# Start of the expert pipeline reordered: early bias, activation and weight transposes for the first experts, one semaphore merged, fewer halved chunk loads

A Trainium2 kernel in raw Bass, reviewed for correctness before it was run.

## The reference

~~~python
import jax, jax.numpy as jnp
from jax import lax
import numpy as np
D_MODEL = 1024
BATCH = 1
SEQ = 256
DEPTH = 1
CHUNK = 64
Q_BLOCK = 128
EPS = 1e-6
D_ATTN = D_MODEL // 2
HEAD_DIM = 64
N_HEADS = D_ATTN // HEAD_DIM
N_IDX_HEADS = 4
IDX_DIM = 64
TOPK_MAX = 256
D_POOL = D_MODEL // 2
POOL_WINDOWS = (2, 4, 8, 16)
N_POOL_GROUPS = len(POOL_WINDOWS)
POOL_GROUP_DIM = D_POOL // N_POOL_GROUPS
N_BRANCH = 2
N_EXPERTS = 32
TOP_K_EXPERTS = 4
D_EXPERT = D_MODEL
SWIGLU_LIMIT = 7.0
SWIGLU_ALPHA = 1.702
_WIDTHS = (D_ATTN, D_ATTN, D_ATTN, N_IDX_HEADS * IDX_DIM, IDX_DIM, N_IDX_HEADS, D_POOL, N_BRANCH * D_MODEL)
D_IN_PROJ = sum(_WIDTHS)
SPLIT_OFFSETS = tuple(int(v) for v in np.cumsum(_WIDTHS)[:-1])
kernel_name = "hybrid_dsa_pool_moe_block"
def _rmsnorm(x, g):
    xf = x.astype(jnp.float32)
    xf = xf * lax.rsqrt(jnp.mean(xf * xf, axis=-1, keepdims=True) + EPS)
    return (xf * g.astype(jnp.float32)).astype(x.dtype)
def _gather_rows(kb, ib):
    return kb[ib]
def _dsa_attention(q, k, v, iq, ik, iw, q_norm_g, k_norm_g):
    B_, S_ = q.shape[0], q.shape[1]
    L = S_
    topk = min(TOPK_MAX, L // 4)
    n_blocks = S_ // Q_BLOCK
    q = _rmsnorm(q, q_norm_g)
    k = _rmsnorm(k, k_norm_g)
    scale = HEAD_DIM ** -0.5
    idx_scale = IDX_DIM ** -0.5
    iw = iw.astype(jnp.float32) * (N_IDX_HEADS ** -0.5)
    key_pos = jnp.arange(S_)
    def to_blocks(a):
        return jnp.swapaxes(a.reshape((B_, n_blocks, Q_BLOCK) + a.shape[2:]), 0, 1)
    def one_block(args):
        qb, iqb, iwb, blk = args
        t = blk * Q_BLOCK + jnp.arange(Q_BLOCK)
        limit = (t // CHUNK + 1) * CHUNK
        admissible = key_pos[None, :] < limit[:, None]
        dots = jnp.einsum('bthd,bsd->bths', iqb, ik).astype(jnp.float32) * idx_scale
        score = jnp.einsum('bths,bth->bts', jax.nn.relu(dots), iwb)
        score = jnp.where(admissible[None], score, -jnp.inf)
        _, sel = lax.top_k(score, topk)
        valid = sel < limit[None, :, None]
        ksel = jax.vmap(_gather_rows)(k, sel)
        vsel = jax.vmap(_gather_rows)(v, sel)
        logits = jnp.einsum('bthd,btkhd->bhtk', qb, ksel).astype(jnp.float32) * scale
        logits = jnp.where(valid[:, None], logits, -jnp.inf)
        p = jax.nn.softmax(logits, axis=-1)
        return jnp.einsum('bhtk,btkhd->bthd', p.astype(vsel.dtype), vsel)
    out = lax.map(one_block, (to_blocks(q), to_blocks(iq), to_blocks(iw), jnp.arange(n_blocks)))
    out = jnp.swapaxes(out, 0, 1).reshape(B_, S_, N_HEADS * HEAD_DIM)
    return out
def _pool_mixer(u, pool_w, pool_b, pool_scale):
    B_, S_, _ = u.shape
    uf = u.astype(jnp.float32)
    csum = jnp.concatenate([jnp.zeros((B_, 1, D_POOL), jnp.float32), jnp.cumsum(uf, axis=1)], axis=1)
    t = jnp.arange(S_)
    groups = []
    for g, w in enumerate(POOL_WINDOWS):
        sl = slice(g * POOL_GROUP_DIM, (g + 1) * POOL_GROUP_DIM)
        lo = jnp.maximum(t + 1 - w, 0)
        cnt = (t + 1 - lo).astype(jnp.float32)
        c = csum[:, :, sl]
        mean = (c[:, 1:] - jnp.take(c, lo, axis=1)) / cnt[None, :, None]
        groups.append(mean - uf[:, :, sl])
    y = jnp.stack(groups, axis=2).astype(u.dtype)
    y = jnp.einsum('bsgc,gcd->bsgd', y, pool_w).reshape(B_, S_, D_POOL)
    return (y + pool_b) * pool_scale
def _moe(h, router_w, router_b, w1, b1, w2, b2):
    B_, S_, D_ = h.shape
    tok = h.reshape(-1, D_)
    logits = (tok @ router_w).astype(jnp.float32) + router_b.astype(jnp.float32)
    topv, topi = lax.top_k(logits, TOP_K_EXPERTS)
    topw = jax.nn.softmax(topv, axis=-1)
    combine = jnp.sum(jax.nn.one_hot(topi, N_EXPERTS, dtype=jnp.float32) * topw[..., None], axis=1)
    out = jnp.zeros(tok.shape, jnp.float32)
    for e in range(N_EXPERTS):
        gu = tok @ w1[e] + b1[e]
        gate = jnp.minimum(gu[:, :D_EXPERT], SWIGLU_LIMIT)
        lin = jnp.clip(gu[:, D_EXPERT:], -SWIGLU_LIMIT, SWIGLU_LIMIT)
        act = (lin + 1) * gate * jax.nn.sigmoid(SWIGLU_ALPHA * gate)
        out = out + combine[:, e:e + 1] * (act @ w2[e] + b2[e])
    return out.reshape(B_, S_, D_).astype(h.dtype)
def setup_inputs(seed: int = 0) -> dict:
    key = jax.random.key(seed)
    ks = jax.random.split(key, 20)
    f32 = jnp.float32
    nrm = lambda k, shape, s: jax.random.normal(k, shape, f32) * s
    return {
        "x": nrm(ks[0], (BATCH, SEQ, D_MODEL), 1.0),
        "attn_norm_g": 1.0 + nrm(ks[1], (DEPTH, D_MODEL), 0.05),
        "w_in": nrm(ks[2], (DEPTH, D_MODEL, D_IN_PROJ), D_MODEL ** -0.5),
        "q_norm_g": 1.0 + nrm(ks[3], (DEPTH, HEAD_DIM), 0.05),
        "k_norm_g": 1.0 + nrm(ks[4], (DEPTH, HEAD_DIM), 0.05),
        "pool_w": nrm(ks[5], (DEPTH, N_POOL_GROUPS, POOL_GROUP_DIM, POOL_GROUP_DIM), POOL_GROUP_DIM ** -0.5),
        "pool_b": nrm(ks[6], (DEPTH, D_POOL), 0.02),
        "pool_scale": 1.0 + nrm(ks[7], (DEPTH, D_POOL), 0.05),
        "w_branch_attn": nrm(ks[8], (DEPTH, D_ATTN, D_MODEL), D_ATTN ** -0.5),
        "w_branch_pool": nrm(ks[9], (DEPTH, D_POOL, D_MODEL), D_POOL ** -0.5),
        "w_out": nrm(ks[10], (DEPTH, D_MODEL, D_MODEL), D_MODEL ** -0.5),
        "ffn_norm_g": 1.0 + nrm(ks[11], (DEPTH, D_MODEL), 0.05),
        "router_w": nrm(ks[12], (DEPTH, D_MODEL, N_EXPERTS), D_MODEL ** -0.5),
        "router_b": nrm(ks[13], (DEPTH, N_EXPERTS), 0.01),
        "expert_w1": nrm(ks[14], (DEPTH, N_EXPERTS, D_MODEL, 2 * D_EXPERT), D_MODEL ** -0.5),
        "expert_b1": nrm(ks[15], (DEPTH, N_EXPERTS, 2 * D_EXPERT), 0.02),
        "expert_w2": nrm(ks[16], (DEPTH, N_EXPERTS, D_EXPERT, D_MODEL), D_EXPERT ** -0.5),
        "expert_b2": nrm(ks[17], (DEPTH, N_EXPERTS, D_MODEL), 0.02),
    }
def reference(x, attn_norm_g, w_in, q_norm_g, k_norm_g, pool_w, pool_b, pool_scale,
              w_branch_attn, w_branch_pool, w_out, ffn_norm_g, router_w, router_b,
              expert_w1, expert_b1, expert_w2, expert_b2):
    B_, S_, _ = x.shape
    for l in range(DEPTH):
        h = _rmsnorm(x, attn_norm_g[l])
        proj = h @ w_in[l]
        q, k, v, iq, ik, iw, u, gates = jnp.split(proj, SPLIT_OFFSETS, axis=-1)
        q = q.reshape(B_, S_, N_HEADS, HEAD_DIM)
        k = k.reshape(B_, S_, N_HEADS, HEAD_DIM)
        v = v.reshape(B_, S_, N_HEADS, HEAD_DIM)
        iq = iq.reshape(B_, S_, N_IDX_HEADS, IDX_DIM)
        y_attn = _dsa_attention(q, k, v, iq, ik, iw, q_norm_g[l], k_norm_g[l])
        y_pool = _pool_mixer(u, pool_w[l], pool_b[l], pool_scale[l])
        g_attn, g_pool = jnp.split(jax.nn.sigmoid(gates.astype(jnp.float32)), N_BRANCH, axis=-1)
        merged = g_attn * (y_attn @ w_branch_attn[l]) + g_pool * (y_pool @ w_branch_pool[l])
        x = x + merged.astype(x.dtype) @ w_out[l]
        h2 = _rmsnorm(x, ffn_norm_g[l])
        x = x + _moe(h2, router_w[l], router_b[l], expert_w1[l], expert_b1[l], expert_w2[l], expert_b2[l])
    return x
_drawn_inputs = setup_inputs
def setup_inputs(seed=0):
    import zlib
    import numpy as np
    out = dict(_drawn_inputs(seed))
    spreads = {}
    factors = {'q_norm_g': 4.13, 'k_norm_g': 3.072, 'expert_b1': 5.503, 'expert_b2': 6.362}
    for name, (base, spread) in spreads.items():
        noise = np.random.default_rng([zlib.crc32(name.encode()), seed]).standard_normal(out[name].shape)
        drawn = base * np.exp(spread * noise) if base else spread * noise
        out[name] = __import__('jax').numpy.asarray(drawn.astype(out[name].dtype))
    for name, factor in factors.items():
        out[name] = (out[name] * factor).astype(out[name].dtype)
    return out
~~~

## The kernel before

This version passed the check below.

Parts that the change does not touch are left out, as marked.

~~~python
from contextlib import ExitStack
import concourse.bass as bass
from concourse import mybir
F32 = mybir.dt.float32
I32 = mybir.dt.int32
ALU = mybir.AluOpType
ACT = mybir.ActivationFunctionType
AX_X = mybir.AxisListType.X
P = 128
BANK = 512
EPS = 1e-6
CHUNK = 64
TOPK_MAX = 256
POOL_WINDOWS = (2, 4, 8, 16)
SWIGLU_LIMIT = 7.0
SWIGLU_ALPHA = 1.702
TOP_EXPERTS = 4
NOT_SELECTED = -1.0e30
INADMISSIBLE = -1.0e38
TAKEN = -3.0e38
SLOTS = 64
FIRST_SLOTS = 64
def block_kernel(nc, x, attn_norm_g, w_in, q_norm_g, k_norm_g, pool_w, pool_b, pool_scale,
                 w_branch_attn, w_branch_pool, w_out, ffn_norm_g, router_w, router_b,
                 expert_w1, expert_b1, expert_w2, expert_b2, out):
    _, T, D = x.shape
    HD = q_norm_g.shape[1]
    DA = w_branch_attn.shape[1]
    H = DA // HD
    G = len(POOL_WINDOWS)
    E = router_w.shape[2]
    FE = expert_w2.shape[2]
    IH, ID = 4, 64
    TT = T // P
    KD = D // P
    KA = DA // P
    TOPK = min(TOPK_MAX, T // 4)
    KEYS = [P * (tt + 1) for tt in range(TT)]
    KEY_AT = [0, KEYS[0]]
    KEYS_ALL = sum(KEYS)
    COL_IQ = 3 * DA
    COL_IK = COL_IQ + IH * ID
    COL_IW = COL_IK + ID
    COL_U = COL_IW + IH
    COL_G = COL_U + DA
    W_IDX = COL_U - COL_IQ
# ... lines 47 to 49 left out
    B_WA, B_WP, B_WO = B_G0 + 4, B_G0 + 5, B_G0 + 6
    N_BLOCKS = B_WO + 2
    POSITIONS = 6
    RING = 10
    EXTRA = RING
    CHUNK_N = 4096
    W1_ROWS, W2_ROWS = CHUNK_N // (2 * FE), CHUNK_N // D
    W1_CHUNKS, W2_CHUNKS = KD // W1_ROWS, KD // W2_ROWS
    CHUNKS = E * (W1_CHUNKS + W2_CHUNKS)
    SLOT_ORDER = (5, 4, 6, 7, 0, 1, 2, 3, 8, EXTRA, 9)
    BLOCK_PLACE = (9, 5, 6, 7, 0, 8)
    S0 = 1
    PAIRS = ((6, 7), (0, 1), (2, 3), (8, 9), (4, 5))
    EXTRA_LAST = 20
    HALVED = (9, 11, 12, 13, 14, 15, 16, 17, 18, 20)
    with ExitStack() as ctx:
        def sb(name, shape, dt=F32):
            return ctx.enter_context(nc.sbuf_tensor(name, shape, dt))
        def sem(name):
            return ctx.enter_context(nc.semaphore(name))
        ring = sb("ring", [P, RING, CHUNK_N])
        def scratch(slot, at, size):
            flat = ring[:, :, :].rearrange("p s n -> p (s n)")
            base = S0 * CHUNK_N + slot * 2048 + at
            return flat[:, base:base + size]
        hT = scratch(0, 0, KD * T).rearrange("p (k t) -> p k t", k=KD)
        kn = scratch(1, 0, TT * DA).rearrange("p (a n) -> p a n", a=TT)
# ... lines 77 to 144 left out
        bank = [ctx.enter_context(nc.psum_tensor(f"bank{i}", [P, BANK], F32)) for i in range(8)]
# ... lines 146 to 153 left out
        HALVES, THIRDS = ((0, 2), (2, 4)), ((0, 2), (2, 3), (3, 4))
        TAIL = {(E - 2, 1): HALVES, (E - 1, 0): HALVES, (E - 1, 1): THIRDS}
        tail_parts = [(e, c, i) for (e, c), parts in TAIL.items() for i in range(len(parts))]
        part_in = [sem(f"part_in{i}") for i in range(len(tail_parts))]
        def tail_in(e, c, i):
            return part_in[tail_parts.index((e, c, i))]
        chunk_used, half_used = sem("chunk_used"), sem("half_used")
        first_gathered, first_hT = sem("first_gathered"), sem("first_hT")
        names = """gain_in idx_late consts inv_ok ident_ok vec_row_ok vec_ps vec_ok x_ss x_rms x_inv inv_diag inv_ps inv_row xT_ps hT_dve hT_act
            idx_ps ik_sb iw_ps idx_sb iw_sb k_ps q_ps kq_sq kq_ss kq_rms kq_norm dots_ps relu_ok mask_ok v_ps v_sb kT_ps kT_sb qT_ps qT_sb logit_ps masked negmax prob_ok uT_ps uT_sb
            gate_ps gate_in gate_sb prob_share probT_ps probT_sb attn_ps attnT_sb diff_ok
            pooled_ps pooled_sb branch_ps merge_ok out_ps x1_ok x1_rms
            x1T_ps x1T_act x1T_dve rw_ok groups_ps groups_sb logits2_ps rt_top rt_exp rt_ok weight_ok weightT_sb first_pick place_ps
            most_ok result_dve result_act stored bias_ok""".split()
        s = {n: sem(n) for n in names}
        dve_step, act_step, pool_step = sem("dve_step"), sem("act_step"), sem("pool_step")
        pick_ok, gathered, hTe_ok, gemm1, gate_ok, sig_ok, half_ok, glu_ok = (
            sem(n) for n in "pick_ok gathered hTe_ok gemm1 gate_ok sig_ok half_ok glu_ok".split())
        put_ok, put_ps, put_sb, actT_ps, actT_sb, gemm2, out_ok, lin_ok, rows_ok, rowsT_ps = (
            sem(n) for n in "put_ok put_ps put_sb actT_ps actT_sb gemm2 out_ok lin_ok rows_ok rowsT_ps".split())
        acc_done = sem("acc_done")
        f_w, f_pick, f_ps, f_hT, f_g1, f_gate, f_sig, f_lin, f_half, f_glu, f_actT, f_actTs, f_g2, f_out, f_ids, f_rows, f_rowsT = (
            sem("f_" + n) for n in "w pick ps hT g1 gate sig lin half glu actT actTs g2 out ids rows rowsT".split())
        block = ctx.enter_context(nc.Block())
        class Chain:
            def __init__(self, eng, step):
                self.eng, self.step, self.n = eng, step, 0
            def link(self, ins):
                self.n += 1
                ins.then_inc(self.step, 1)
                self.eng.wait_ge(self.step, self.n)
        def at_block(i):
            return ring[:, BLOCK_PLACE[i % POSITIONS], :]
# ... lines 187 to 204 left out
        PROB_JOBS = [[(0, 4 * j + i, 0) for i in range(4)] for j in range(2)] + [
            [(1, 2 * j + i // 2, i % 2) for i in range(4)] for j in range(4)]
        PROB_AT = {u: BANK * j + P * i for j, job in enumerate(PROB_JOBS) for i, u in enumerate(job)}
        GATE_BANK = [2, 3, 4, 5]
# ... lines 209 to 215 left out
        TURN = 5
        W1_WIDE, W2_WIDE = TURN + 1, TURN
        PAIRED = range(w1_chunk(W1_WIDE, 0), w1_chunk(E - 1, 0))
        APART = [w2_chunk(e, 0) // 2 for e in range(2 * TURN - 1, E - 2, TURN)]
# ... lines 220 to 248 left out
        TURN_CHUNKS = TURN * (W1_CHUNKS + W2_CHUNKS)
# ... lines 250 to 261 left out
        def w2_wide(e):
            return expert_w2[0][bass.ds(e, 1), :, :].rearrange("a (p k) n -> p (a k n)", p=P)
        def every(ap, step, j):
            at = j // step * step * P
            return ap[:, at:at + step * P].rearrange("p (n k) -> p k n", k=step)[:, j % step, :]
        def pairs(ap, h):
            return ap[:, :].rearrange("p (n k) -> p n k", k=KD)[:, :, KD // 2 * h:KD // 2 * (h + 1)]
        PASSES = -(-(T - FIRST_SLOTS) // SLOTS)
        PASS_DMAS = W1_CHUNKS + W2_CHUNKS
# ... lines 271 to 532 left out
        def _(act):
# ... lines 534 to 591 left out
            for tt in range(TT):
                act.wait_ge(s["kT_ps"], tt + 1)
                nc.scalar.copy(kT[:, :, tt * P:(tt + 1) * P], bank[tt][:, :].rearrange("p (k t) -> p k t", k=KA)).then_inc(s["kT_sb"], 1)
            for tt in range(TT):
                act.wait_ge(s["v_ps"], tt + 1)
                nc.scalar.activation(v[:, tt, :], bank[2 + tt][:, :], ACT.Copy, scale=inv_rms(tt)).then_inc(s["v_sb"], 1)
            for b in range(2):
                act.wait_ge(s["uT_ps"], b + 1)
                nc.scalar.copy(uT[:, 2 * b:2 * b + 2, :], bank[6 + b][:, :].rearrange("p (g t) -> p g t", g=2)).then_inc(s["uT_sb"], 1)
            for tt in range(TT):
                act.wait_ge(s["negmax"], tt + 1)
# ... lines 603 to 609 left out
            def probT_out(j):
                act.wait_ge(s["probT_ps"], j + 1)
                nc.scalar.copy(probsT[:, j * BANK:(j + 1) * BANK], bank[6 + j % 2][:, :]).then_inc(s["probT_sb"], 1)
            sigmoid(0, 0)
            sigmoid(0, 1)
# ... lines 615 to 642 left out
            for b in range(2):
                act.wait_ge(s["x1T_ps"], b + 1)
                nc.scalar.copy(x1T[:, b, :, :], bank[4 + b][:, :].rearrange("p (k t) -> p k t", k=4)).then_inc(s["x1T_act"], 1)
            act.wait_ge(s["x1_ok"], 3)
            square_sum(1, 0, BANK, part1)
# ... lines 648 to 650 left out
            chain.link(nc.scalar.activation(more1, more1, ACT.Identity, bias=part1, scale=1.0 / D))
            act.wait_ge(s["x1T_ps"], 3)
            nc.scalar.copy(x1T[:, 2, :, :], bank[4][:, :].rearrange("p (k t) -> p k t", k=4)).then_inc(s["x1T_act"], 1)
            act.wait_ge(s["x1_ok"], 5)
            square_sum(1, 3 * BANK // 2, BANK // 2, rms1)
            nc.scalar.activation(rms1, rms1, ACT.Sqrt, bias=more1, scale=1.0 / D).then_inc(s["x1_rms"], 1)
            for tt in range(TT):
                act.wait_ge(s["rt_top"], tt + 1)
                nc.scalar.activation(rexp[:, tt, :], logit[:, tt, :], ACT.Exp, bias=rsum[:, tt, 0:1]).then_inc(s["rt_exp"], 1)
            chain.link(nc.scalar.activation(stats[:, 0, 0:1], eps[:, 0:1], ACT.Sigmoid))
            def sigmoid_gate(e):
                act.wait_ge(gate_ok, e + 1)
                nc.scalar.activation(sig_e, gate_e, ACT.Sigmoid, scale=SWIGLU_ALPHA).then_inc(sig_ok, 1)
            def rows_out(e):
                act.wait_ge(gathered, e)
                nc.scalar.copy(rows_e, ps_gather[:, :]).then_inc(rows_ok, 1)
            def actT_out(e, wide):
                act.wait_ge(actT_ps, e + 1)
                if wide:
                    copy_act_wide(actT_e, ps_gate).then_inc(actT_sb, 1)
                else:
                    nc.scalar.copy(actT_e, ps_gate[:, :]).then_inc(actT_sb, 1)
            def putT_out(e):
                act.wait_ge(put_ps, e + 1)
                nc.scalar.copy(putT[:, :], ps_out[:, 0:T]).then_inc(put_sb, 1)
            def out_out(e):
                act.wait_ge(gemm2, e + 1)
                act.wait_ge(glu_ok, e + 2)
                nc.scalar.copy(out_e, ps_out[:, :]).then_inc(out_ok, 1)
            sigmoid_gate(0)
            act.wait_ge(put_ps, 1)
            nc.scalar.copy(weightT, ps_out[:, T:2 * T]).then_inc(s["weightT_sb"], 1)
            putT_out(0)
            rows_out(1)
            actT_out(0, False)
            def expert(e, wide):
                sigmoid_gate(e + 1)
                rows_out(e + 2)
                out_out(e)
                actT_out(e + 1, wide)
                putT_out(e + 1)
            for e in range(TURN):
                expert(e, e + 1 >= W2_WIDE)
            with act.Fori(0, (E - 2) // TURN - 1) as i:
                for j in range(TURN):
                    expert(i * TURN + TURN + j, True)
            for h in range(2):
                act.wait_ge(gate_ok, E + h)
                nc.scalar.activation(pairs(sig_e, h), pairs(gate_e, h), ACT.Sigmoid, scale=SWIGLU_ALPHA).then_inc(sig_ok, 1)
            act.wait_ge(put_ps, E)
            nc.scalar.copy(putT_last, ps_gather[:, 0:T]).then_inc(put_sb, 1)
            for h in range(2):
                act.wait_ge(actT_ps, E + h)
                copy_act_wide(actT_last, (ps_gate, ps_lin)[h], slice(2 * h, 2 * h + 2)).then_inc(actT_sb, 1)
            out_out(E - 2)
            act.wait_ge(gemm2, E)
            nc.scalar.copy(out_last, ps_gather[:, :]).then_inc(out_ok, 1)
            act.wait_ge(s["most_ok"], 1)
            most_reg = act.value_load(most_i[0:1, 0:1], min_val=0, max_val=T)
            with act.If(most_reg > FIRST_SLOTS):
                with act.Fori(0, PASSES * E) as n:
                    act.wait_ge(f_ps, n + 1)
                    nc.scalar.copy(putT[:, :], ps_out[:, 0:T])
                    nc.scalar.copy(rows_e, ps_gather[:, :]).then_inc(f_rows, 1)
                    act.wait_ge(f_gate, n + 1)
                    nc.scalar.activation(sig_e, gate_e, ACT.Sigmoid, scale=SWIGLU_ALPHA).then_inc(f_sig, 1)
                    act.wait_ge(f_actT, n + 1)
                    nc.scalar.copy(actT_e, ps_gate[:, :]).then_inc(f_actTs, 1)
                    act.wait_ge(f_g2, n + 1)
                    nc.scalar.copy(out_e, ps_out[:, :]).then_inc(f_out, 1)
                act.wait_ge(acc_done, 2 * TT * (PASSES * E + 1))
            for tt, j in enumerate((1, 2)):
                act.wait_ge(acc_done, j + 1)
                nc.scalar.copy(xs[:, tt, (1 - tt) * BANK:(2 - tt) * BANK], acc[j][:, :]).then_inc(s["result_act"], 1)
            for tt in range(TT):
                cols = slice((1 - tt) * BANK, (2 - tt) * BANK)
# ... lines 727 to 729 left out
        def _(dve):
            chain = Chain(dve, dve_step)
            nc.vector.memset(eps[:, :], EPS).then_inc(s["vec_ok"], 1)
            dve.wait_ge(s["vec_ps"], 1)
            nc.vector.tensor_copy(vecs[:, V_G1:V_PB], ps_out[:, V_G1:V_PB]).then_inc(s["vec_ok"], 1)
            gain = vecs[:, V_G1:V_G1 + KD].rearrange("p (k a) -> p k a", a=1).to_broadcast([P, KD, P])
            dve.wait_ge(s["vec_ok"], 2)
# ... lines 737 to 740 left out
            def invert_rms(tt):
                dve.wait_ge(s["x_rms"], tt + 1)
                chain.link(nc.vector.reciprocal(inv_rms(tt), inv_rms(tt)))
                nc.vector.tensor_scalar(weight[:, tt, :], ident[:, :], inv_rms(tt), None, ALU.mult).then_inc(s["inv_diag"], 1)
            scale_xT(0, 0)
            scale_xT(0, 1)
# ... lines 747 to 750 left out
            for tt in range(TT):
                nc.vector.tensor_scalar(inv_dot(tt), inv_rms(tt), ID ** -0.5, None, ALU.mult).then_inc(s["x_inv"], 1)
                nc.vector.tensor_scalar(inv_iw(tt), inv_rms(tt), IH ** -0.5, None, ALU.mult).then_inc(s["x_inv"], 1)
                nc.vector.tensor_scalar(eps_heads(tt), stats[:, 0, tt:tt + 1], EPS / D, EPS * EPS, ALU.mult, ALU.add).then_inc(s["x_inv"], 1)
            dve.wait_ge(s["inv_ps"], 1)
            nc.vector.tensor_copy(inv_row, bank[7][:, 0:T]).then_inc(s["inv_row"], 1)
            chain.link(nc.vector.tensor_reduce(mod_e[:, :], ident[:, :].rearrange("p (q e) -> p e q", q=4), AX_X, ALU.add))
            build_bias_pick(0).then_inc(s["bias_ok"], 1)
            dve.wait_ge(s["consts"], 2 + G)
            nc.vector.reciprocal(inv_count[:, :, :], inv_count[:, :, :]).then_inc(s["inv_ok"], 1)
            def norm_heads(n, src, dst):
                dve.wait_ge(s["kq_sq"], n + 1)
                nc.vector.tensor_reduce(head_ss[:, n, :], heads(squares), AX_X, ALU.add).then_inc(s["kq_ss"], 1)
                dve.wait_ge(s["kq_rms"], n + 1)
                chain.link(nc.vector.reciprocal(head_ss[:, n, :], head_ss[:, n, :]))
# ... lines 766 to 827 left out
            gain = vecs[:, V_G2:V_G2 + KD].rearrange("p (k a) -> p k a", a=1).to_broadcast([P, KD, E])
            nc.vector.tensor_tensor(rw[:, :, :], rw[:, :, :], gain, ALU.mult).then_inc(s["rw_ok"], 1)
            gate_in(2)
            attn_out(0)
# ... lines 832 to 837 left out
            for j in range(KD // 2):
# ... lines 839 to 844 left out
                chain.link(nc.vector.tensor_tensor(g_p, p_ps, g_p, ALU.mult))
                nc.vector.tensor_tensor(mergedT[:, two, :], mergedT[:, two, :], g_p, ALU.add).then_inc(s["merge_ok"], 1)
            def add_out(n, tt, cols, ps):
                dve.wait_ge(s["out_ps"], n)
                nc.vector.tensor_tensor(xs[:, tt, cols], xs[:, tt, cols], ps, ALU.add).then_inc(s["x1_ok"], 1)
            def choose(tt):
                rstd = inv_x1(tt)
                dve.wait_ge(s["x1_rms"], tt + 1)
                chain.link(nc.vector.reciprocal(rstd, rstd))
                dve.wait_ge(s["logits2_ps"], tt + 1)
                logits = (bank[7][:, 2 * P:2 * P + E], bank[2][:, 0:E])[tt]
                chain.link(nc.vector.scalar_tensor_tensor(out=logit[:, tt, :], in0=logits, scalar=rstd, in1=rb[:, :], op0=ALU.mult, op1=ALU.add))
                chain.link(nc.vector.max(rt8[:, tt, :], logit[:, tt, :]))
                chain.link(nc.vector.memset(rt8[:, tt, TOP_EXPERTS:8], TAKEN))
                chain.link(nc.vector.match_replace(out=chosen[:, tt, :], in_to_replace=rt8[:, tt, :],
                                                   in_values=logit[:, tt, :], imm_value=TAKEN))
                nc.vector.tensor_scalar(chosen[:, tt, :], chosen[:, tt, :], TAKEN / 2, None, ALU.is_lt).then_inc(s["rt_ok"], 1)
                nc.vector.tensor_scalar(rsum[:, tt, 0:1], rt8[:, tt, 0:1], -1.0, None, ALU.mult).then_inc(s["rt_top"], 1)
            def weigh(tt):
                dve.wait_ge(s["rt_exp"], tt + 1)
                chain.link(nc.vector.tensor_tensor(rexp[:, tt, :], rexp[:, tt, :], chosen[:, tt, :], ALU.mult))
                chain.link(nc.vector.tensor_reduce(rsum[:, tt, 1:2], rexp[:, tt, :], AX_X, ALU.add))
                chain.link(nc.vector.reciprocal(rsum[:, tt, 2:3], rsum[:, tt, 1:2]))
                share = rexp[:, tt, :].rearrange("p (a e) -> p a e", a=1).to_broadcast([P, 4, E])
                nc.vector.tensor_scalar(weight[:, tt, :].rearrange("p (a e) -> p a e", a=4), share, rsum[:, tt, 2:3], None,
                                        ALU.mult).then_inc(s["weight_ok"], 1)
            def locate(tt):
                dve.wait_ge(s["place_ps"], tt + 1)
                chain.link(nc.vector.scalar_tensor_tensor(out=place[:, tt, :], in0=ps_out[:, tt * E:(tt + 1) * E], scalar=1.0,
                                                          in1=chosen[:, tt, :], op0=ALU.add, op1=ALU.mult))
                nc.vector.tensor_scalar(pick[:, tt, :], slot_id[:, 0:SLOTS], place[:, tt, 0:1], inv_x1(tt),
                                        ALU.is_equal, ALU.mult).then_inc(s["first_pick"], 1)
            add_out(1, 0, slice(0, BANK), bank[0][:, :])
            add_out(2, 0, slice(BANK, D), bank[1][:, :])
            add_out(3, 1, slice(0, BANK), bank[2][:, :])
            add_out(4, 1, slice(BANK, BANK + BANK // 2), bank[3][:, 0:BANK // 2])
            dve.wait_ge(s["groups_ps"], 1)
            nc.vector.tensor_copy(weight[:, 0, :], bank[7][:, 0:P]).then_inc(s["groups_sb"], 1)
            choose(0)
            locate(0)
            dve.wait_ge(s["x1T_ps"], 4)
            nc.vector.tensor_copy(x1T[:, 3, 0:2, :], bank[5][:, 0:BANK // 2].rearrange("p (k t) -> p k t", k=2)).then_inc(s["x1T_dve"], 1)
            add_out(5, 1, slice(BANK + BANK // 2, D), bank[0][:, 0:BANK // 2])
            dve.wait_ge(s["x1T_ps"], 5)
            nc.vector.tensor_copy(x1T[:, 3, 2:4, :], bank[1][:, 0:BANK // 2].rearrange("p (k t) -> p k t", k=2)).then_inc(s["x1T_dve"], 1)
            choose(1)
            locate(1)
            weigh(0)
            def rows_in(e, gain_at):
                dve.wait_ge(rowsT_ps, e + 1)
                rowsT_out(gain_at).then_inc(hTe_ok, 1)
            def by_rows(ap):
                return ap.rearrange("p (k n) -> p n k", k=KD)
            def glu(e, wide):
                dve.wait_ge(gemm1, e + 1)
                nc.vector.tensor_scalar(gate_e, ps_gate[:, :], SWIGLU_LIMIT, None, ALU.min).then_inc(gate_ok, 1)
                nc.vector.tensor_scalar(lin_e, ps_lin[:, :], SWIGLU_LIMIT, -SWIGLU_LIMIT, ALU.min, ALU.max).then_inc(lin_ok, 1)
                dve.wait_ge(gate_ok, e + 1)
                dve.wait_ge(lin_ok, e + 1)
                nc.vector.scalar_tensor_tensor(out=lin_e, in0=lin_e, scalar=1.0, in1=gate_e, op0=ALU.add,
                                               op1=ALU.mult).then_inc(half_ok, 1)
                dve.wait_ge(half_ok, e + 1)
                dve.wait_ge(sig_ok, e + 1)
                if wide:
                    lin, sig = (ap.rearrange("p (n k) -> p n k", k=KD) for ap in (lin_e, sig_e))
                    nc.vector.tensor_tensor(by_rows(act_e), lin, sig, ALU.mult).then_inc(glu_ok, 1)
                else:
                    nc.vector.tensor_tensor(act_e, lin_e, sig_e, ALU.mult).then_inc(glu_ok, 1)
            def glu_last():
                for h in range(2):
                    dve.wait_ge(gemm1, E)
                    nc.vector.tensor_scalar(pairs(gate_e, h), pairs(ps_gate, h), SWIGLU_LIMIT, None, ALU.min).then_inc(gate_ok, 1)
                    nc.vector.tensor_scalar(pairs(lin_e, h), pairs(ps_lin, h), SWIGLU_LIMIT, -SWIGLU_LIMIT,
                                            ALU.min, ALU.max).then_inc(lin_ok, 1)
                for h in range(2):
                    dve.wait_ge(gate_ok, E + h)
                    dve.wait_ge(lin_ok, E + h)
                    nc.vector.scalar_tensor_tensor(out=pairs(lin_e, h), in0=pairs(lin_e, h), scalar=1.0, in1=pairs(gate_e, h),
                                                   op0=ALU.add, op1=ALU.mult).then_inc(half_ok, 1)
                    dve.wait_ge(half_ok, E + h)
                    dve.wait_ge(sig_ok, E + h)
                    nc.vector.tensor_tensor(by_rows(act_last)[:, :, KD // 2 * h:KD // 2 * (h + 1)], pairs(lin_e, h), pairs(sig_e, h),
                                            ALU.mult).then_inc(glu_ok, 1)
            for half, (ready, done) in enumerate(((first_gathered, first_hT), (rowsT_ps, hTe_ok))):
                dve.wait_ge(ready, 1)
                gain = vecs[:, V_G2 + 4 * half:V_G2 + 4 * half + 4].rearrange("p (j a) -> p j a", a=1).to_broadcast([P, 4, SLOTS])
                nc.vector.tensor_tensor(hTe.rearrange("p (j h n) -> p j h n", j=4, h=2)[:, :, half, :],
                                        first_ps[half][:, 0:4 * SLOTS].rearrange("p (j n) -> p j n", j=4), gain, ALU.mult).then_inc(done, 1)
            build_pick(slot_id, 1).then_inc(pick_ok, 1)
            dve.wait_ge(s["place_ps"], TT + 1)
            chain.link(nc.vector.tensor_reduce(most[0:1, 0:1], ps_out[0:1, 2 * E:3 * E], AX_X, ALU.max))
            nc.vector.tensor_copy(most_i[0:1, 0:1], most[0:1, 0:1]).then_inc(s["most_ok"], 1)
            weigh(1)
            dve.wait_ge(s["weight_ok"], TT)
            build_put(slot_id, 0).then_inc(put_ok, 1)
            def following(e, gain_at):
                build_bias_pick(e + 1).then_inc(s["bias_ok"], 1)
                rows_in(e + 1, gain_at)
            def next_put(e):
                dve.wait_ge(put_ps, e + 1)
                build_put(slot_id, e + 1).then_inc(put_ok, 1)
            def expert(e, wide, gain_at):
                glu(e, wide)
                following(e, gain_at)
                build_pick(slot_id, e + 2).then_inc(pick_ok, 1)
                next_put(e)
            for e in range(TURN):
                expert(e, e >= W2_WIDE, V_G2)
            with dve.Fori(0, (E - 2) // TURN - 1) as i:
                for j in range(TURN):
                    expert(i * TURN + TURN + j, True, V_G2W)
            glu(E - 2, True)
            following(E - 2, V_G2W)
            next_put(E - 2)
            glu_last()
            most_reg = dve.value_load(most_i[0:1, 0:1], min_val=0, max_val=T)
            with dve.If(most_reg > FIRST_SLOTS):
                with dve.Fori(0, PASSES) as r:
                    dve.wait_ge(acc_done, r * (2 * TT * E) + 2 * TT)
                    nc.vector.tensor_scalar(slot_id[:, :], slot_id[:, :], float(SLOTS), None, ALU.add).then_inc(f_ids, 1)
                    with dve.Fori(0, E) as e:
                        n = r * E + e
# ... lines 967 to 984 left out
            for tt in range(TT):
                j, cols = 3 * tt, slice(tt * BANK, (tt + 1) * BANK)
                dve.wait_ge(acc_done, j + 1)
                nc.vector.tensor_tensor(xs[:, tt, cols], xs[:, tt, cols], acc[j][:, :], ALU.add).then_inc(s["result_dve"], 1)
        @block.tensor
        def _(pe):
# ... lines 991 to 995 left out
            pe.wait_ge(s["gain_in"], 16)
            pe.transpose(ps_out[:, V_G1:V_PB], gain_rows[:, :], ident[0:8, 0:8]).then_inc(s["vec_ps"], 1)
            for tt in range(TT):
                pe.wait_ge(x_in[tt], 16)
# ... lines 1000 to 1170 left out
            def transpose_x1(tt, blocks, ps):
                for j, k in enumerate(blocks):
                    mm = pe.transpose(ps[:, j * P:(j + 1) * P], every(xs[:, tt, :], W1_ROWS, k), ident[:, :])
                mm.then_inc(s["x1T_ps"], 1)
            def route_by_groups():
                for k in range(KD):
                    c = k % 4
                    mm = pe.matmul(bank[7][E * c:E * (c + 1), 0:P], rw[:, k, :], x1T[:, k // 4, c, :], start=(k < 4), stop=(k >= 4),
                                   skip_group_check=True, tile_position=(0, E * c))
                mm.then_inc(s["groups_ps"], 1)
            def add_groups():
                pe.wait_ge(s["groups_sb"], 1)
                pe.matmul(bank[7][:, 2 * P:2 * P + E], weight[:, 0, :], mod_e[:, :], start=True, stop=True).then_inc(s["logits2_ps"], 1)
            def route(blocks):
                for k in blocks:
                    mm = pe.matmul(bank[2][:, 0:E], x1T[:, 2 + k // 4, k % 4, :], rw[:, k, :], start=(k == 0), stop=(k == KD - 1))
                if k == KD - 1:
                    mm.then_inc(s["logits2_ps"], 1)
            def place_tokens(tt):
                pe.wait_ge(s["rt_ok"], tt + 1)
                for at, w in (((0, before), (E, ones), (2 * E, ones)), ((E, before),))[tt]:
                    mm = pe.matmul(ps_out[:, at:at + E], w[:, :], chosen[:, tt, :], start=(tt == 0 and at == 0),
                                   stop=True, skip_group_check=True)
                mm.then_inc(s["place_ps"], 1)
            def count_tokens():
                pe.matmul(ps_out[:, 2 * E:3 * E], ones[:, :], chosen[:, 1, :], start=False, stop=True,
                          skip_group_check=True).then_inc(s["place_ps"], 1)
            def transpose_weight():
                pe.wait_ge(s["weight_ok"], TT)
                for tt in range(TT):
                    pe.transpose(ps_out[:, T + tt * P:T + (tt + 1) * P], weight[:, tt, :], ident[:, :])
            def add_x1(j):
                pe.matmul(acc[j][:, :], ident[:, :], xs[:, j // 2, (j % 2) * BANK:(j % 2 + 1) * BANK], start=False, stop=True,
                          skip_group_check=True)
            def start_acc():
                pe.wait_ge(s["weightT_sb"], 1)
                pe.wait_ge(b2_in, 16 * 4)
                for j in range(2 * TT):
                    rows = slice(E * j, E * (j + 1))
                    pe.matmul(acc[j][:, :], weightT[rows, (j // 2) * P:(j // 2 + 1) * P], b2_rows[rows, :],
                              start=True, stop=True, skip_group_check=True)
            for j in range(KD // 2):
                branches(j)
# ... lines 1214 to 1225 left out
            project_out(1, hi_a, bank[3][:, 0:BANK // 2])
            pe.wait_ge(s["rw_ok"], 1)
            pe.wait_ge(s["x1T_act"], 2)
            route_by_groups()
            pe.wait_ge(s["x1_ok"], 3)
# ... lines 1231 to 1238 left out
            project_out(1, hi_b, bank[0][:, 0:BANK // 2], range(6, 8))
            pe.wait_ge(s["x1T_act"], 3)
            route(range(0, 3))
            pe.wait_ge(s["x1_ok"], 5)
            transpose_x1(1, range(6, 8), bank[1])
            route(range(3, 4))
            pe.wait_ge(s["x1T_dve"], 1)
            route(range(4, 6))
            pe.wait_ge(s["x1T_dve"], 2)
            route(range(6, 8))
            pe.wait_ge(s["bias_ok"], 1)
            up_bias(pe)
            pe.wait_ge(s["first_pick"], 1)
            gather_first(pe, 0, 0, range(0, 2))
            place_tokens(1)
            gather_first(pe, 0, 0, range(2, 4))
            gather_first(pe, 0, 1)
            pe.wait_ge(s["first_pick"], 2)
            gather_first(pe, 1, 0).then_inc(first_gathered, 1)
            gather_first(pe, 1, 1).then_inc(rowsT_ps, 1)
            count_tokens()
            def up_early(w, c):
                up(pe, w, c, range(0, 1)).then_inc(half_used, 1)
                return up(pe, w, c, range(1, W1_ROWS))
            def down_early(w, c):
                down(pe, w, c, range(0, W2_ROWS // 2)).then_inc(half_used, 1)
                return down(pe, w, c, range(W2_ROWS // 2, W2_ROWS))
# ... lines 1266 to 1268 left out
                return down(pe, w, c, wide=True)
            def up_first():
                pe.wait_ge(first_hT, 1)
                for c in range(W1_CHUNKS):
                    w, landed = chunk_at(0, w1_chunk(0, c))
                    pe.wait_ge(*landed)
                    if c == 2:
                        pe.wait_ge(hTe_ok, 1)
                    mm = up_early(w, c)
                    if c < W1_CHUNKS - 1:
                        mm.then_inc(chunk_used, 1)
                mm.then_inc(gemm1, 1)
            def up_expert(i, j, up_chunk):
                e = i * TURN + j
                pe.wait_ge(s["bias_ok"], e + 1)
                pe.wait_ge(actT_sb, e)
                up_bias(pe)
                pe.wait_ge(hTe_ok, e + 1)
                for c in range(W1_CHUNKS):
                    w, landed = chunk_at(i, w1_chunk(j, c))
                    pe.wait_ge(*landed)
                    mm = up_chunk(w, c)
                    if c < W1_CHUNKS - 1:
                        mm.then_inc(chunk_used, 1)
                mm.then_inc(gemm1, 1)
            def up_last():
                pe.wait_ge(s["bias_ok"], E)
                pe.wait_ge(actT_sb, E - 1)
                up_bias(pe)
                pe.wait_ge(hTe_ok, E)
                for c in range(W1_CHUNKS):
                    w, landed = chunk_halves(w1_chunk(E - 1, c)), chunk_landed(w1_chunk(E - 1, c))
                    pe.wait_ge(*landed)
                    mm = up_whole(w, c)
                mm.then_inc(gemm1, 1)
            def down_expert(i, j, down_chunk):
                e = i * TURN + j
                pe.wait_ge(actT_sb, e + 1)
                pe.wait_ge(put_sb, e + 1)
                for c in range(W2_CHUNKS):
# ... lines 1309 to 1314 left out
            def down_tail(e, c, ps, actT):
# ... lines 1316 to 1318 left out
                return mm
            def gather_expert(e):
                pe.wait_ge(pick_ok, e)
                for tt in range(TT):
                    mm = gather(pe, tt)
                mm.then_inc(gathered, 1)
            def transpose_act_expert(e, wide):
                pe.wait_ge(glu_ok, e + 1)
                (transpose_act_wide if wide else transpose_act)(pe).then_inc(actT_ps, 1)
            def transpose_rows_expert(e, wide):
                pe.wait_ge(rows_ok, e)
                transpose_rows(pe, 2 * W1_ROWS if wide else W1_ROWS).then_inc(rowsT_ps, 1)
            def transpose_put_expert(e):
                pe.wait_ge(put_ok, e + 1)
                transpose_put(pe).then_inc(put_ps, 1)
            up_first()
            transpose_weight()
            transpose_put_expert(0)
            gather_expert(1)
            start_acc()
            transpose_act_expert(0, False)
            transpose_rows_expert(1, False)
            def step(i, j, up_chunk, down_chunk, act_wide, rows_wide):
                e = i * TURN + j
                up_expert(i, j + 1, up_chunk)
                gather_expert(e + 2)
                down_expert(i, j, down_chunk)
                transpose_act_expert(e + 1, act_wide)
                transpose_rows_expert(e + 2, rows_wide)
                pe.wait_ge(out_ok, e + 1)
                scatter(pe)
                transpose_put_expert(e + 1)
            for j in range(TURN):
                step(0, j, up_early, down_early, j + 1 >= W2_WIDE, j + 2 >= W1_WIDE)
                if j in (1, 2):
                    add_x1(j)
            with pe.Fori(0, (E - 2) // TURN - 1) as i:
                for j in range(TURN):
                    step(i, TURN + j, up_whole, down_wide, True, True)
            up_last()
            pe.wait_ge(put_ok, E)
            transpose_put(pe, ps_gather).then_inc(put_ps, 1)
            pe.wait_ge(actT_sb, E - 1)
            pe.wait_ge(put_sb, E - 1)
            pe.wait_ge(*chunk_landed(w2_chunk(E - 2, 0)))
            down(pe, chunk_halves(w2_chunk(E - 2, 0)), 0, wide=True)
            for h in range(2):
                pe.wait_ge(glu_ok, E + h)
                transpose_act_wide(pe, range(2 * h, 2 * h + 2), (ps_gate, ps_lin)[h], act_last).then_inc(actT_ps, 1)
            down_tail(E - 2, 1, ps_out, actT_e).then_inc(gemm2, 1)
            pe.wait_ge(put_sb, E)
            pe.wait_ge(actT_sb, E + 1)
            down_tail(E - 1, 0, ps_gather, actT_last)
            pe.wait_ge(out_ok, E - 1)
# ... lines 1373 to 1402 left out
_INS = ["x", "attn_norm_g", "w_in", "q_norm_g", "k_norm_g", "pool_w", "pool_b", "pool_scale", "w_branch_attn",
        "w_branch_pool", "w_out", "ffn_norm_g", "router_w", "router_b", "expert_w1", "expert_b1", "expert_w2",
        "expert_b2"]
_OUTS = [((1, 256, 1024), "float32")]
def kernel(**inputs):
# ... lines 1408 to 1413 left out
    for name in _INS:
        a = _np.ascontiguousarray(inputs[name])
        arrays[f"in_{name}_dram"] = a
        args.append(nc.dram_tensor(f"in_{name}_dram", a.shape, _mybir.dt.from_np(a.dtype), kind="ExternalInput").ap())
    for i, (shape, dtype) in enumerate(_OUTS):
        dt = _mybir.dt.from_np(_np.dtype(dtype))
        args.append(nc.dram_tensor(f"out_{i}_dram", shape, dt, kind="ExternalOutput").ap())
# ... lines 1421 to 1424 left out
~~~

## The change

The change shortens the gap between expert 0's up-projection and expert 1's. Expert 1's bias is placed in PSUM as soon as the Vector engine has read expert 0's gate and linear halves. Expert 0's activation is transposed into `bank[3]`, so `ps_gate` need not wait for it. The router-weight transpose and the start of the accumulators move behind expert 1's up-projection, and `half_ok` is folded into `lin_ok`, which now counts two per expert.

~~~diff
--- before.py
+++ after.py
@@ -60,9 +60,9 @@
     BLOCK_PLACE = (9, 5, 6, 7, 0, 8)
     S0 = 1
     PAIRS = ((6, 7), (0, 1), (2, 3), (8, 9), (4, 5))
     EXTRA_LAST = 20
-    HALVED = (9, 11, 12, 13, 14, 15, 16, 17, 18, 20)
+    HALVED = (9, 11, 12, 15, 16, 20)
     with ExitStack() as ctx:
         def sb(name, shape, dt=F32):
             return ctx.enter_context(nc.sbuf_tensor(name, shape, dt))
         def sem(name):
@@ -162,14 +162,14 @@
         names = """gain_in idx_late consts inv_ok ident_ok vec_row_ok vec_ps vec_ok x_ss x_rms x_inv inv_diag inv_ps inv_row xT_ps hT_dve hT_act
             idx_ps ik_sb iw_ps idx_sb iw_sb k_ps q_ps kq_sq kq_ss kq_rms kq_norm dots_ps relu_ok mask_ok v_ps v_sb kT_ps kT_sb qT_ps qT_sb logit_ps masked negmax prob_ok uT_ps uT_sb
             gate_ps gate_in gate_sb prob_share probT_ps probT_sb attn_ps attnT_sb diff_ok
             pooled_ps pooled_sb branch_ps merge_ok out_ps x1_ok x1_rms
-            x1T_ps x1T_act x1T_dve rw_ok groups_ps groups_sb logits2_ps rt_top rt_exp rt_ok weight_ok weightT_sb first_pick place_ps
+            x1T_ps x1T_act x1T_dve rw_ok groups_ps groups_sb logits2_ps rt_top rt_exp rt_ok weight_ps weight_ok weightT_sb first_pick place_ps
             most_ok result_dve result_act stored bias_ok""".split()
         s = {n: sem(n) for n in names}
         dve_step, act_step, pool_step = sem("dve_step"), sem("act_step"), sem("pool_step")
-        pick_ok, gathered, hTe_ok, gemm1, gate_ok, sig_ok, half_ok, glu_ok = (
-            sem(n) for n in "pick_ok gathered hTe_ok gemm1 gate_ok sig_ok half_ok glu_ok".split())
+        pick_ok, gathered, hTe_ok, gemm1, gate_ok, sig_ok, glu_ok = (
+            sem(n) for n in "pick_ok gathered hTe_ok gemm1 gate_ok sig_ok glu_ok".split())
         put_ok, put_ps, put_sb, actT_ps, actT_sb, gemm2, out_ok, lin_ok, rows_ok, rowsT_ps = (
             sem(n) for n in "put_ok put_ps put_sb actT_ps actT_sb gemm2 out_ok lin_ok rows_ok rowsT_ps".split())
         acc_done = sem("acc_done")
         f_w, f_pick, f_ps, f_hT, f_g1, f_gate, f_sig, f_lin, f_half, f_glu, f_actT, f_actTs, f_g2, f_out, f_ids, f_rows, f_rowsT = (
@@ -677,13 +677,14 @@
                 act.wait_ge(gemm2, e + 1)
                 act.wait_ge(glu_ok, e + 2)
                 nc.scalar.copy(out_e, ps_out[:, :]).then_inc(out_ok, 1)
             sigmoid_gate(0)
-            act.wait_ge(put_ps, 1)
+            rows_out(1)
+            putT_out(0)
+            act.wait_ge(actT_ps, 1)
+            nc.scalar.copy(actT_e, bank[3][:, :]).then_inc(actT_sb, 1)
+            act.wait_ge(s["weight_ps"], 1)
             nc.scalar.copy(weightT, ps_out[:, T:2 * T]).then_inc(s["weightT_sb"], 1)
-            putT_out(0)
-            rows_out(1)
-            actT_out(0, False)
             def expert(e, wide):
                 sigmoid_gate(e + 1)
                 rows_out(e + 2)
                 out_out(e)
@@ -899,12 +900,12 @@
                 dve.wait_ge(gemm1, e + 1)
                 nc.vector.tensor_scalar(gate_e, ps_gate[:, :], SWIGLU_LIMIT, None, ALU.min).then_inc(gate_ok, 1)
                 nc.vector.tensor_scalar(lin_e, ps_lin[:, :], SWIGLU_LIMIT, -SWIGLU_LIMIT, ALU.min, ALU.max).then_inc(lin_ok, 1)
                 dve.wait_ge(gate_ok, e + 1)
-                dve.wait_ge(lin_ok, e + 1)
+                dve.wait_ge(lin_ok, 2 * e + 1)
                 nc.vector.scalar_tensor_tensor(out=lin_e, in0=lin_e, scalar=1.0, in1=gate_e, op0=ALU.add,
-                                               op1=ALU.mult).then_inc(half_ok, 1)
-                dve.wait_ge(half_ok, e + 1)
+                                               op1=ALU.mult).then_inc(lin_ok, 1)
+                dve.wait_ge(lin_ok, 2 * e + 2)
                 dve.wait_ge(sig_ok, e + 1)
                 if wide:
                     lin, sig = (ap.rearrange("p (n k) -> p n k", k=KD) for ap in (lin_e, sig_e))
                     nc.vector.tensor_tensor(by_rows(act_e), lin, sig, ALU.mult).then_inc(glu_ok, 1)
@@ -917,12 +918,12 @@
                     nc.vector.tensor_scalar(pairs(lin_e, h), pairs(ps_lin, h), SWIGLU_LIMIT, -SWIGLU_LIMIT,
                                             ALU.min, ALU.max).then_inc(lin_ok, 1)
                 for h in range(2):
                     dve.wait_ge(gate_ok, E + h)
-                    dve.wait_ge(lin_ok, E + h)
+                    dve.wait_ge(lin_ok, 2 * E - 1 + h)
                     nc.vector.scalar_tensor_tensor(out=pairs(lin_e, h), in0=pairs(lin_e, h), scalar=1.0, in1=pairs(gate_e, h),
-                                                   op0=ALU.add, op1=ALU.mult).then_inc(half_ok, 1)
-                    dve.wait_ge(half_ok, E + h)
+                                                   op0=ALU.add, op1=ALU.mult).then_inc(lin_ok, 1)
+                    dve.wait_ge(lin_ok, 2 * E + 1 + h)
                     dve.wait_ge(sig_ok, E + h)
                     nc.vector.tensor_tensor(by_rows(act_last)[:, :, KD // 2 * h:KD // 2 * (h + 1)], pairs(lin_e, h), pairs(sig_e, h),
                                             ALU.mult).then_inc(glu_ok, 1)
             for half, (ready, done) in enumerate(((first_gathered, first_hT), (rowsT_ps, hTe_ok))):
@@ -936,21 +937,25 @@
             nc.vector.tensor_copy(most_i[0:1, 0:1], most[0:1, 0:1]).then_inc(s["most_ok"], 1)
             weigh(1)
             dve.wait_ge(s["weight_ok"], TT)
             build_put(slot_id, 0).then_inc(put_ok, 1)
+            build_bias_pick(1).then_inc(s["bias_ok"], 1)
             def following(e, gain_at):
                 build_bias_pick(e + 1).then_inc(s["bias_ok"], 1)
                 rows_in(e + 1, gain_at)
             def next_put(e):
                 dve.wait_ge(put_ps, e + 1)
                 build_put(slot_id, e + 1).then_inc(put_ok, 1)
-            def expert(e, wide, gain_at):
+            def expert(e, wide, gain_at, first=False):
                 glu(e, wide)
-                following(e, gain_at)
+                if first:
+                    rows_in(1, gain_at)
+                else:
+                    following(e, gain_at)
                 build_pick(slot_id, e + 2).then_inc(pick_ok, 1)
                 next_put(e)
             for e in range(TURN):
-                expert(e, e >= W2_WIDE, V_G2)
+                expert(e, e >= W2_WIDE, V_G2, e == 0)
             with dve.Fori(0, (E - 2) // TURN - 1) as i:
                 for j in range(TURN):
                     expert(i * TURN + TURN + j, True, V_G2W)
             glu(E - 2, True)
@@ -1197,9 +1202,10 @@
                           skip_group_check=True).then_inc(s["place_ps"], 1)
             def transpose_weight():
                 pe.wait_ge(s["weight_ok"], TT)
                 for tt in range(TT):
-                    pe.transpose(ps_out[:, T + tt * P:T + (tt + 1) * P], weight[:, tt, :], ident[:, :])
+                    mm = pe.transpose(ps_out[:, T + tt * P:T + (tt + 1) * P], weight[:, tt, :], ident[:, :])
+                mm.then_inc(s["weight_ps"], 1)
             def add_x1(j):
                 pe.matmul(acc[j][:, :], ident[:, :], xs[:, j // 2, (j % 2) * BANK:(j % 2 + 1) * BANK], start=False, stop=True,
                           skip_group_check=True)
             def start_acc():
@@ -1277,13 +1283,14 @@
                     mm = up_early(w, c)
                     if c < W1_CHUNKS - 1:
                         mm.then_inc(chunk_used, 1)
                 mm.then_inc(gemm1, 1)
-            def up_expert(i, j, up_chunk):
+            def up_expert(i, j, up_chunk, first=False):
                 e = i * TURN + j
-                pe.wait_ge(s["bias_ok"], e + 1)
-                pe.wait_ge(actT_sb, e)
-                up_bias(pe)
+                if not first:
+                    pe.wait_ge(s["bias_ok"], e + 1)
+                    pe.wait_ge(actT_sb, e)
+                    up_bias(pe)
                 pe.wait_ge(hTe_ok, e + 1)
                 for c in range(W1_CHUNKS):
                     w, landed = chunk_at(i, w1_chunk(j, c))
                     pe.wait_ge(*landed)
@@ -1331,26 +1338,34 @@
             def transpose_put_expert(e):
                 pe.wait_ge(put_ok, e + 1)
                 transpose_put(pe).then_inc(put_ps, 1)
             up_first()
-            transpose_weight()
+            gather_expert(1)
+            pe.wait_ge(s["bias_ok"], 2)
+            pe.wait_ge(gate_ok, 1)
+            pe.wait_ge(lin_ok, 1)
+            up_bias(pe)
+            transpose_rows_expert(1, False)
             transpose_put_expert(0)
-            gather_expert(1)
-            start_acc()
-            transpose_act_expert(0, False)
-            transpose_rows_expert(1, False)
-            def step(i, j, up_chunk, down_chunk, act_wide, rows_wide):
+            pe.wait_ge(glu_ok, 1)
+            transpose_act(pe, range(4), bank[3]).then_inc(actT_ps, 1)
+            def step(i, j, up_chunk, down_chunk, act_wide, rows_wide, first=False):
                 e = i * TURN + j
-                up_expert(i, j + 1, up_chunk)
+                up_expert(i, j + 1, up_chunk, first)
+                if first:
+                    transpose_weight()
                 gather_expert(e + 2)
+                if first:
+                    pe.wait_ge(actT_sb, 1)
+                    start_acc()
                 down_expert(i, j, down_chunk)
                 transpose_act_expert(e + 1, act_wide)
                 transpose_rows_expert(e + 2, rows_wide)
                 pe.wait_ge(out_ok, e + 1)
                 scatter(pe)
                 transpose_put_expert(e + 1)
             for j in range(TURN):
-                step(0, j, up_early, down_early, j + 1 >= W2_WIDE, j + 2 >= W1_WIDE)
+                step(0, j, up_early, down_early, j + 1 >= W2_WIDE, j + 2 >= W1_WIDE, j == 0)
                 if j in (1, 2):
                     add_x1(j)
             with pe.Fori(0, (E - 2) // TURN - 1) as i:
                 for j in range(TURN):
~~~

## The check

The check is the build for the chip, then a run in the instruction-level simulator with its race detector on. The run must end, and the outputs must be finite and agree with the reference within bounds. The ways it can end:

A. it passes
B. a data race: two accesses to the same memory (SBUF, PSUM or DRAM) that nothing orders, a PSUM bank conflict among them
C. a semaphore race: a wait that different increments can meet, or an increment or clear that is not ordered with a wait and can change what the wait sees
D. deadlock or hang: instructions wait on each other for ever, whether the build finds the cycle, the simulator stops, or the run times out
E. NaN or inf turns up in an output or on the way
F. wrong values: finite, but they differ from the reference by more than the check allows
G. a read of memory that was never written or still holds another tile's data, or an access out of bounds
H. the build refuses the kernel: no space, an operand or instruction that the hardware rules do not allow, or a check of the builder such as low-precision accumulation
I. the chip stops the program with an error

## The review, before the run

**`ps_out` (least trusted).** The old order put both `transpose_weight()` and `transpose_put_expert(0)` ahead of the single signal `put_ps`. ScalarE read both halves of the bank after that. The next TensorE write, `down_expert(0)`, waited on `put_sb`.

The new TensorE order is:
- `transpose_put_expert(0)` into `ps_out[:, 0:T]`
- `transpose_act` into `bank[3]`
- `up_expert(0, 1)` with `first=True`
- `transpose_weight()` into `ps_out[:, T:2*T]`

ScalarE's `putT_out(0)` reads `ps_out[:, 0:T]` once `put_ps` reaches 1. The question is what tells TensorE that this read is over before it writes columns 256–511 of the same bank.

TensorE's waits between the two writes are:
- `glu_ok` 1, which follows `sig_ok` 1, and that comes from `sigmoid_gate(0)`, before `putT_out(0)`.
- `hTe_ok` 2, which follows `rowsT_ps` 2 and `rows_ok` 1, and `rows_out(1)` also comes before `putT_out(0)`.
- The chunk landings. No visible ScalarE instruction after `putT_out(0)` issues those DMAs.
- `weight_ok` TT, which comes from the Vector engine before the expert loop.

The first wait that implies the read is done is `pe.wait_ge(actT_sb, 1)`, and it stands after `transpose_weight()`. The write and the read are therefore unordered.

The columns are disjoint (0–255 against 256–511). However, both lie in one 2 KiB bank and cover the same partitions. The Trainium skill's PSUM page says a collision goes by bank and 32-partition quadrant, even for disjoint columns.

In time, expert 1's whole up-projection separates the two accesses, so they probably never overlap. Only a check of ordering at bank level would object. The older code splits halves over two banks, as in `(ps_gate, ps_lin)[h]`, which fits a rule at that level. Waiting on `put_sb` 1 before `transpose_weight()` would close it.

**`ps_gate`, `ps_lin`: safe.** The early `up_bias` waits on `gate_ok` 1 and `lin_ok` 1, after both PSUM reads of `glu(0)`. The transpose now goes to `bank[3]`, so nothing overwrites the bias before `up_expert` accumulates.

**`bank[3]`: safe if it is one of `acc`.** Its last earlier reader is the Vector product of `first_ps[1]`, which raises `hTe_ok` to 1, and `up_first` waits for that. The new reader signals `actT_sb`, and TensorE waits for 1 before `start_acc()`. Later experts return to `ps_gate`, guarded by `actT_sb` e.

**Bias pick: safe.** `build_bias_pick(1)` follows the Vector wait on `rowsT_ps` 1, and TensorE issues that signal after the first `up_bias`. `bias_ok` reaches 2 before the loop. `following(1)` brings it to 3, which `up_expert` for expert 2 waits on.

**`lin_ok`: safe.** Each `glu(e)` adds two, with waits 2e+1 and 2e+2. Before `glu_last` it stands at 62. The two clips bring 63 and 64, and the products bring 65 and 66. The waits are 63, 65, 64, 66, as written. All increments come from the Vector engine in order.

**`ps_gather`, rows and pick: safe.** `gather_expert(1)` follows `hTe_ok` 1 inside `up_first`. `gather_expert(2)` follows `hTe_ok` 2. The second pick is built after `rowsT_ps` 2, so the first gather has finished.

**`weightT`, `actT_e`, `act_e`: safe as far as shown.** `start_acc` waits on `weightT_sb`, and `down_expert(0)` comes after it. `gemm1` 2 orders the transpose of `act_e` before `glu(1)` writes it. An overlap of `weightT` with `actT_e` in the omitted definitions would matter, but nothing shows one.

**Deadlock: none found.** ScalarE waits for `weight_ps` after copying `actT_e`. TensorE reaches that transpose needing only earlier ScalarE work.

**Build: small risk.** `transpose_act(pe, range(4), bank[3])` relies on an omitted signature. `HALVED` drops chunks 13, 14, 17 and 18, and its load bookkeeping is omitted. `half_ok` has no visible user left.

**Numerics:** the arithmetic is unchanged.

A 0.34, B 0.55, C 0.02, D 0.02, E 0.01, F 0.02, G 0.01, H 0.02, I 0.01

Forecast: B.

## The result

The version failed with a data race.

~~~text
PsumBankConflict: PSUM bank conflict (core 0): PE WRITE(bank6) and the earlier Activation READ(bank6) both use PSUM bank 6, partitions 0-31, and nothing orders them: the earlier instruction is Activation instruction #106 and engine PE is only synchronized with Activation instructions through #105. Two engines may not access one 2048-byte PSUM bank within the same 32-partition quadrant at the same time, reads included and whether or not their bytes overlap (here partitions 0-127 on Activation and 0-127 on PE): the bank is one single-ported RAM per partition and the hardware does not arbitrate. On trn2 the NEFF runs to completion and NRT reports TRAINIUM_NC_ERROR_TYPE_PSUM_COLLISION (NRT_EXEC_COMPLETED_WITH_ERR, code 1004), a colliding read can return corrupted data and a colliding Activation or DVE write is mostly dropped; measured for every pairing of a PE write, an Activation read or write and a DVE read or write in one block, clean across quadrants and across banks. Order the two with a semaphore wait, or put them on different banks. (neuron-cc's scheduler fences such pairs, in a pass concourse does not run; Tile serializes the accesses to each PSUM bank.)
Prior Instruction I-617 : ACT TensorCopy wait:S[put_ps]>=1 out=[dt.float32@putT_set:[[256, 128], [1, 256]]] in=[dt.float32@bank6_set:[[512, 128], [1, 256]]]  update:S[put_sb]++1
Current Instruction I-2339 :  PE Matmult wait:S[weight_ok]>=2 out=[dt.float32@bank6_set+256:[[512, 128], [1, 128]]] in=[dt.float32@ident_set:[[128, 128], [1, 128]], dt.float32@weight_set:[[256, 128], [1, 128]]] start_tensor_calc=True stop_tensor_calc=True is_transpose=True tile_size=(128, 128) tile_position=(0, 0) 
~~~

## The repair

A later version passed the same check. Against the failing version:

~~~diff
--- before.py
+++ after.py
@@ -1346,18 +1346,19 @@
             up_bias(pe)
             transpose_rows_expert(1, False)
             transpose_put_expert(0)
             pe.wait_ge(glu_ok, 1)
             transpose_act(pe, range(4), bank[3]).then_inc(actT_ps, 1)
             def step(i, j, up_chunk, down_chunk, act_wide, rows_wide, first=False):
                 e = i * TURN + j
                 up_expert(i, j + 1, up_chunk, first)
                 if first:
+                    pe.wait_ge(put_sb, 1)
                     transpose_weight()
                 gather_expert(e + 2)
                 if first:
                     pe.wait_ge(actT_sb, 1)
                     start_acc()
                 down_expert(i, j, down_chunk)
                 transpose_act_expert(e + 1, act_wide)
                 transpose_rows_expert(e + 2, rows_wide)
                 pe.wait_ge(out_ok, e + 1)
~~~

## Why

The tool's `bank6` is the bank the code calls `ps_out`. The earlier access is the copy in `putT_out(0)`: it waits for `put_ps` at 1, reads 256 columns from the bank's start and raises `put_sb`. The later access is the first transpose in `transpose_weight()`: it waits for `weight_ok` at 2 and writes 128 columns at offset 256, which is `T`.

Before the change, TensorE wrote both parts of the bank first, the weight transpose and then the put transpose, and raised `put_ps` once. ScalarE read both parts after that. The next TensorE write to the bank came in `down_expert(0)`, behind `pe.wait_ge(put_sb, e + 1)`, which is 1 for expert 0.

The change moved `transpose_weight()` behind the up-projection of expert 1 and gave it its own signal, `weight_ps`. The order on `ps_out` is now:

1. TensorE: `transpose_put_expert(0)` writes columns 0–255 and raises `put_ps`.
2. ScalarE: `putT_out(0)` reads columns 0–255.
3. TensorE: `transpose_weight()` writes columns 256–511.

Nothing orders step 2 before step 3. Between steps 1 and 3 TensorE waits on `glu_ok` 1, `hTe_ok` 2, chunk landings and `weight_ok`. `glu_ok` 1 needs `sig_ok` 1, from `sigmoid_gate(0)`. `hTe_ok` 2 needs `rowsT_ps` 2, whose transpose waited on `rows_ok` 1 from `rows_out(1)`. Both ScalarE instructions stand before `putT_out(0)` in code order. That agrees with the message: TensorE is synchronized through Activation #105, and the read is #106. The waits that do cover the read, among them `pe.wait_ge(actT_sb, 1)` and the `put_sb` wait in `down_expert(0)`, come after the write.

The columns are disjoint, so no value is overwritten. The conflict is over one bank in the same partitions.

The repair adds one line, `pe.wait_ge(put_sb, 1)`, directly before `transpose_weight()`. `put_sb` can only reach 1 through the copy in `putT_out(0)`, because `putT_out(1)` needs `put_ps` at 2, which TensorE raises later. The write therefore starts after the read has finished. This is a real ordering, not a silenced check. It adds no cycle: ScalarE reaches that copy through `gate_ok` 1, `gathered` 1 and `put_ps` 1, and TensorE's share of each precedes the new wait.

The repair touches nothing else. The folding of `half_ok` into `lin_ok`, the early `up_bias`, the transpose into `bank[3]`, the shorter `HALVED` and the early bias pick all stay, and that version passed the check. The folding of `half_ok` into `lin_ok` and the shorter `HALVED` have nothing to do with this fault. The same holds for the ScalarE copy of `weightT`: `weight_ps` comes after the write, and `weightT_sb` gates `start_acc()`.

The evidence does not settle whether the two accesses ever met in time. The message reports missing order, not a measured overlap.

## On a chip

Harm is possible if the read and the write really overlap. The PSUM page of the Trainium skill says such a pair on one bank and quadrant raises a collision error even at disjoint columns and that colliding reads mostly return wrong data, which here could spoil `putT` for expert 0; the tool message names the same error and says that a colliding read can return corrupted data. In the code a whole up-projection lies between the put transpose and the write, so an overlap would need ScalarE to be held up for that long, and nothing shown measures it.

## The review in hindsight

The review was right, on the letter and on the place. The deciding step was to list every TensorE wait between the write that raises `put_ps` and `transpose_weight()`, and to ask of each which ScalarE instruction it proves finished. All of them stopped at `rows_out(1)` or earlier, and the message's #105 against #106 says the same.

It also named the `put_sb` wait that the repair adds.

One real flaw is the sentence "Only a check of ordering at bank level would object." It rests on "they probably never overlap", a guess about timing that no line of code enforces, and it makes the objection sound like a matter for the checker alone, although the PSUM rule it cites is a hardware rule. That guess goes with the 0.34 left on A. The appeal to `(ps_gate, ps_lin)[h]` shows only that two banks were used there, not why.

## What to carry to other kernels

When one signal that covered two writes to a PSUM bank is split, and one of the writes moves later, look for the other engine's read of the first part and find the wait that ends it before the moved write. Disjoint columns do not help: order is needed per bank and 32-partition quadrant, reads included. List each wait in between and name the last instruction of the other engine that it proves finished; if the read comes after all of these, the order is missing.
